# A change to a kernel

A Trainium2 kernel in Tile for eight cores. Each change is traced through the code before it is run; then its result is given, and at the end why.

## The inputs

From the reference program:

~~~python
D_MODEL = 1024
BATCH = 1
SEQ = 256
DEPTH = 1
DEC_BATCH = 1
DEC_SEQ = 2048
PAST_LEN = 128
GRID_W = 64
WIN_ROWS = 8
WIN_COLS = 16
NA_HEADS = 8
NA_HEAD_DIM = D_MODEL // 16
NA_WIDTH = NA_HEADS * NA_HEAD_DIM
F_GROUPS = 8
F_GROUP_DIM = D_MODEL // 16
F_WIDTH = F_GROUPS * F_GROUP_DIM
MIX_WIDTH = NA_WIDTH + F_WIDTH
IN_WIDTH = 4 * NA_WIDTH + 2 * F_WIDTH
Q_BLOCK_COLS = 16
N_COL_BLOCKS = GRID_W // Q_BLOCK_COLS
K_SLAB_COLS = 2 * Q_BLOCK_COLS
RMS_EPS = 1e-6
NEG_INF = -1e30
kernel_name = 'hybrid_na_fourier_encoder'
_drawn_inputs = setup_float32
def setup_float32(seed: int = 0) -> dict:
    key = jax.random.key(0)
    ks = jax.random.split(key, 12)
    f32 = jnp.float32
    nrm = lambda k, shp: jax.random.normal(k, shp, f32)
    return {
        'x_prompt': nrm(ks[0], (BATCH, SEQ, D_MODEL)),
        'x_sample': nrm(ks[1], (DEC_BATCH, DEC_SEQ, D_MODEL)),
        'w_in': nrm(ks[2], (DEPTH, D_MODEL, IN_WIDTH)) * D_MODEL ** -0.5,
        'rpb': nrm(ks[3], (DEPTH, NA_HEADS, 2 * WIN_ROWS - 1, 2 * WIN_COLS - 1)) * 0.5,
        'w_fourier': nrm(ks[4], (DEPTH, F_WIDTH, F_WIDTH)) * F_WIDTH ** -0.5,
        'b_fourier': nrm(ks[5], (DEPTH, F_WIDTH)) * 0.01,
        'g_pre': 1.0 + 0.1 * nrm(ks[6], (DEPTH, D_MODEL)),
        'g_na': 1.0 + 0.1 * nrm(ks[7], (DEPTH, NA_WIDTH)),
        'g_f': 1.0 + 0.1 * nrm(ks[8], (DEPTH, F_WIDTH)),
        'w_out': nrm(ks[9], (DEPTH, MIX_WIDTH, D_MODEL)) * MIX_WIDTH ** -0.5,
        'g_post': 1.0 + 0.1 * nrm(ks[10], (DEPTH, D_MODEL)),
    }
def setup_float32(seed=0):
    import zlib
    import numpy as np
    out = dict(_drawn_inputs(seed))
    spreads = {}
    factors = {'b_fourier': 7.811}
    for name, (base, spread) in spreads.items():
        noise = np.random.default_rng([zlib.crc32(name.encode()), seed]).standard_normal(out[name].shape)
        drawn = base * np.exp(spread * noise) if base else spread * noise
        out[name] = __import__('jax').numpy.asarray(drawn.astype(out[name].dtype))
    for name, factor in factors.items():
        out[name] = (out[name] * factor).astype(out[name].dtype)
    return out
def setup_inputs():
    return {k: jnp.asarray(v).astype(jnp.bfloat16) for k, v in setup_float32(0).items()}
~~~

## The kernel

This version passes the check below.

~~~python
import contextlib
import numpy as np
import ml_dtypes
from concourse import mybir
import concourse.bass as bass
from concourse.libnrt import get_dma_mask_from_physical, logical_to_physical_core_id
BF = mybir.dt.bfloat16
F32 = mybir.dt.float32
ALU = mybir.AluOpType
ACTF = mybir.ActivationFunctionType
EPS = 1e-6
BIG = 1e30
NWARM = 14
SW, SWP = 64, 128
NPA, NPP = 23 * SW, 7 * SWP
def input_shard_spec():
    c = ("core_a", "core_b", "hbm")
    return {
        "x_prompt": (None, c, None),
        "x_sample": (None, c, None),
        "rpb": (None, c, None, None),
    }
def phys_of(arm, r):
    lg = arm.logical - arm.logical % 8 + r
    return logical_to_physical_core_id(lg, 0, trn_type="TRN2")
def bf(a):
    return np.ascontiguousarray(a).astype(ml_dtypes.bfloat16)
def make_consts():
    c = np.arange(64)
    ang = 2 * np.pi * np.outer(c, c) / 64
    C, S = np.cos(ang), np.sin(ang)
    perm = np.array([4 * (n % 16) + n // 16 for n in range(64)])
    ch = np.zeros((128, 64))
    chan = np.zeros((16, 4), int)
    for i in range(16):
        for sl in range(2):
            t = 4 * i + 2 * sl
            if sl == 0 and i == 15:
                ch[:64, t], ch[:64, t + 1] = C[perm, 32], C[perm, 0]
                chan[i, 0], chan[i, 1] = 32, 0
            else:
                s_ = 2 * i + 2 if sl == 0 else 2 * i + 1
                ch[:64, t], ch[:64, t + 1] = C[perm, s_], S[perm, s_]
                chan[i, 2 * sl], chan[i, 2 * sl + 1] = s_, 64 - s_
    cp = np.array([chan[n % 16, n // 16] for n in range(64)])
    sc = 1.0 / np.sqrt(256 * 64)
    chp = np.zeros((128, 256))
    chp[:64] = np.concatenate([C[:, cp], S[:, cp], -S[:, cp], -C[:, cp]], 1)[perm] * sc
    k1 = np.arange(128)[None, :]
    s_ = np.arange(128)
    n1p = np.arange(128)[:, None]
    n1s = (s_ // 16 * 16 + s_ % 4 * 4 + s_ // 4 % 4)[:, None]
    G = np.zeros((128, 18, 2, 128))
    for n2 in range(18):
        if n2 < 16:
            a = 2 * np.pi * ((k1 * (16 * n1s + n2)) % 2048) / 2048
        else:
            a = 2 * np.pi * ((k1 * (2 * n1p + n2 - 16)) % 256) / 256
        G[:, n2, 0] = np.cos(a)
        G[:, n2, 1] = np.sin(a)
    W2 = np.zeros((2, 16, 2, 2, 2, 8, 2, 2, 2))
    for n2 in range(16):
        for k2 in range(16):
            a = 2 * np.pi * ((n2 * k2) % 16) / 16
            co, si = np.cos(a), np.sin(a)
            for last in range(2):
                for sl in range(2):
                    w = W2[last, n2, :, sl, :, k2 // 2, sl, :, k2 % 2]
                    if last and sl == 0:
                        w[0, 0, 0] = w[0, 1, 1] = co
                        w[1, 0, 0] = w[1, 1, 1] = -si
                    else:
                        w[0, 0, :] = co
                        w[1, 0, :] = -si
                        w[0, 1, 0], w[0, 1, 1] = -si, si
                        w[1, 1, 0], w[1, 1, 1] = -co, co
    W2 = W2.reshape(2, 128, 64) / np.sqrt(2048 * 64)
    ka = np.zeros((64, 8, 288))
    for R in range(8):
        for f in range(256):
            ka[(4 * R + f % 4) % 16, R, f] = 1
            ka[16 + f // 4 % 32, R, f] = 1
        for f in range(32):
            ka[R % 2 * 32 + f, R, 256 + f] = 1
    qa = np.zeros((64, 18, 128))
    inside = lambda start, n, m: [(start + d) % m for d in range(n)]
    for p in range(128):
        for j in range(4):
            for i in range(4):
                gr, qc = 8 * i + p // 64 * 4 + p % 4, 16 * j + p // 4 % 16
                qa[:48, 4 * j + i, p] = BIG
                qa[inside(min(max(gr - 4, 0), 24), 8, 16), 4 * j + i, p] = 0
                qa[[16 + m for m in inside(min(max(qc - 8, 0), 48), 16, 32)], 4 * j + i, p] = 0
        for a in range(2):
            ws = min(max(p % 64 - 8, 0), 48)
            qa[:, 16 + a, p] = BIG
            qa[ws:ws + 16, 16 + a, p] = 0
    small = np.concatenate([ch, chp, W2[0], W2[1], np.ones((128, 4))], 1)
    r = np.arange(128)
    mm = np.concatenate([r[:, None] % w == r[None, :] % w for w in (32, 64)], 1).astype(np.float32)
    return bf(np.eye(128)), bf(small), bf(G.reshape(128, 18 * 2 * 128)), mm, bf(ka.reshape(64, -1)), bf(qa.reshape(64, -1))
def kernel(tc, ins, outs):
    nc = tc.nc
    G8 = [list(range(8))]
    id_np, small_np, G_np, mm_np, ka_np, qa_np = make_consts()
    id_d = nc.inline_tensor(id_np, name="c_id")
    small_d = nc.inline_tensor(small_np, name="c_small")
    G_d = nc.inline_tensor(G_np, name="c_G")
    mm_d = nc.inline_tensor(mm_np, name="c_mm")
    ka_d = nc.inline_tensor(ka_np, name="c_ka")
    qa_d = nc.inline_tensor(qa_np, name="c_qa")
    NS = small_np.shape[1]
    xs, xp = ins["x_sample"][0], ins["x_prompt"][0]
    w_in = ins["w_in"][0]
    wov = ins["w_out"][0]
    padd = nc.dram_tensor("padd", [16 * (NPA + 1)], BF)
    paddP = nc.dram_tensor("paddP", [64 * (NPP + 1)], BF)
    ET = mybir.EngineType
    BQ, BK, BV, BZA, BU, BZF = 0, 512, 1024, 1536, 2048, 2560
    V, S, P, T = nc.vector, nc.scalar, nc.gpsimd, nc.tensor
    with contextlib.ExitStack() as st:
        pool = st.enter_context(tc.sbuf_pool(name="sb", bufs=1))
        wpool = st.enter_context(tc.sbuf_pool(name="wp", bufs=1))
        rot = st.enter_context(tc.sbuf_pool(name="rot", bufs=2))
        rot3 = st.enter_context(tc.sbuf_pool(name="rot3", bufs=3))
        pj_pool = st.enter_context(tc.psum_pool(name="pj", bufs=3))
        qk_pool = st.enter_context(tc.psum_pool(name="qk", bufs=2))
        py_pool = st.enter_context(tc.psum_pool(name="py", bufs=3))
        pj = lambda: pj_pool.tile([128, 512], F32, name="pj")
        py = lambda: py_pool.tile([128, 512], F32, name="py")
        nbank = [0]
        def bank():
            nbank[0] += 1
            return (pj, qk)[nbank[0] // 2 % 2]()
        qk = lambda: qk_pool.tile([128, 512], F32, name="qk")
        st.enter_context(tc.manual_schedule(engines={ET.PE, ET.Activation, ET.DVE, ET.Pool, ET.SP}))
        def sbt(shape, dt, name):
            return pool.tile(shape, dt, name=name)
        idt = sbt([128, 128], BF, "idt")
        ident = idt[:]
        small = sbt([128, NS], BF, "small")
        xn = sbt([128, 2, 1024], BF, "xn")
        xpn = sbt([32, 1024], BF, "xpn")
        rp = sbt([64, 465], BF, "rp")
        vt = sbt([16, 128], BF, "vt")
        gna = sbt([128, 4], BF, "gna")
        wuk, wqv = (wpool.tile([128, 16, 512], BF, name=n) for n in ("wuk", "wqv"))
        W = {BU: wuk[:, 0:8], BK: wuk[:, 8:16], BQ: wqv[:, 0:8], BV: wqv[:, 8:16]}
        W.update({b_: wpool.tile([128, 8, 512], BF, name=f"w{b_}")[:] for b_ in (BZA, BZF)})
        Gs = wpool.tile([128, 18, 2, 128], BF, name="Gs")
        wf = sbt([128, 4, 512], BF, "wf")
        wo = sbt([128, 8, 1024], BF, "wo")
        gpost = sbt([128, 512], BF, "gpost")
        xr = sbt([128, 4, 512], BF, "xr")
        gpostP = sbt([128, 256], BF, "gpostP")
        xrP = sbt([128, 256], BF, "xrP")
        mm_ = sbt([128, 256], F32, "mm_")
        chC, chP, W2, W2l = small[:, 0:64], small[:, 64:320], small[:, 320:384], small[:, 384:448]
        ones = small[:, 448:449]
        hT = sbt([128, 8, 288], BF, "hT")
        src = {t: sbt([128, 4, 288], BF, "s_" + t) for t in "kqv"}
        su, sup = sbt([128, 4, 256], BF, "su"), sbt([128, 4, 32], BF, "sup")
        kd, qd, vd = (sbt([128, 8, 288], BF, "d_" + t) for t in "kqv")
        q2 = sbt([128, 18, 128], BF, "q2")
        vp = sbt([128, 256], BF, "vp")
        us = wpool.tile([128, 8, 256], BF, name="us")
        up = sbt([128, 8, 32], BF, "up")
        zs = sbt([128, 8, 288], BF, "zs")
        vecs = sbt([128, 16], F32, "vecs")
        halfg = sbt([128, 8], F32, "halfg")
        nhalf = sbt([128, 1], F32, "nhalf")
        yT = sbt([64, 4, 8, 64], BF, "yT")
        yTP = sbt([64, 8, 32], BF, "yTP")
        yf_src = sbt([64, 16, 128], BF, "yf_src")
        yfP_src = sbt([64, 256], BF, "yfP_src")
        fx = sbt([128, 4, 256], BF, "fx")
        fxP = sbt([128, 4, 32], BF, "fxP")
        ya = sbt([128, 4, 4, 64], BF, "ya")
        yaP = sbt([128, 4, 32], BF, "yaP")
        pad = sbt([64, NPA + NPP], BF, "pad")
        raw = sbt([128, 16, SW], BF, "raw")
        raw2 = sbt([128, 4, 48, 4], BF, "raw2")
        rawP = sbt([128, 6, SWP], BF, "rawP")
        vS = sbt([128, 34, 64], BF, "vS")
        ssx = sbt([128, 4], F32, "ssx")
        inv = sbt([128, 4], F32, "inv")
        xsc = wpool.tile([128, 3, 1024], BF, name="xsc")
        warm = sbt([128, 512], BF, "warm")
        nc.sync.dma_start(out=xpn[:], in_=xp)
        for h in range(2):
            nc.sync.dma_start(out=xn[:, h], in_=xs.rearrange("(r h c) d -> h c r d", r=4, h=2)[h])
        nc.sync.dma_start(out=idt[:], in_=id_d[:])
        hold = [None]
        def load(out, in_):
            d = nc.sync.dma_start(out=out, in_=in_)
            if hold[0] is not None:
                tc.add_manual_dep(d.ins, hold[0].ins.name, mybir.DependencyInfo(mybir.DependencyClass.Sync, mybir.DependencyReason.DATA), reason="let the exchange go first")
                hold[0] = None
            return d
        def load_w(base, k0=0, k1=8):
            load(W[base][:, k0:k1], w_in.rearrange("(k p) n -> p k n", p=128)[:, k0:k1, base:base + 512])
        load_w(BU, 0, 4)
        nc.sync.dma_start(out=vt[0:8], in_=ins["g_pre"][0].rearrange("(k p) -> k p", p=128))
        nc.sync.dma_start(out=vt[8:12], in_=ins["b_fourier"][0].rearrange("(k p) -> k p", p=128))
        nc.sync.dma_start(out=vt[12:16], in_=ins["g_f"][0].rearrange("(k p) -> k p", p=128))
        load_w(BU, 4, 8)
        load_w(BK)
        nc.sync.dma_start(out=rp[:], in_=ins["rpb"][0].rearrange("a b c -> a (b c)").to_broadcast([64, 465]))
        load_w(BQ)
        nc.sync.dma_start(out=gna[:], in_=ins["g_na"][0].rearrange("(q j) -> q j", j=4))
        V.memset(warm[:], 0.0)
        actw = sbt([128, 1], F32, "actw")
        S.activation(out=actw[:], in_=warm[:, 0:1], func=ACTF.Exp)
        V.memset(nhalf[:], -0.5)
        P.memset(pad[:], 0.0)
        wps = py()
        for i in range(NWARM):
            T.matmul(wps[:], lhsT=warm[:, 0:128], rhs=warm[:], start=True, stop=True)
        def rsqrt(out, ss, n, Pn=128):
            t = rot3.tile([128, 1], F32, name="rs_t")
            V.tensor_scalar(out=t[:Pn], in0=ss, scalar1=1.0 / n, scalar2=EPS, op0=ALU.mult, op1=ALU.add)
            P.tensor_tensor(out=out, in0=t[:Pn], in1=nhalf[:Pn], op=ALU.pow)
        xt = [(xn[:, 0], 128), (xn[:, 1], 128), (xpn[:], 32)]
        ssh = sbt([128, 4], F32, "ssh")
        def rms(i):
            xa, Pn = xt[i]
            S.activation(out=xsc[:Pn, i, 0:512], in_=xa[:, 0:512], func=ACTF.Square, scale=1.0 / 32, accum_out=ssx[:Pn, i:i + 1])
            V.tensor_tensor_reduce(out=xsc[:Pn, i, 512:1024], in0=xa[:, 512:1024], in1=xa[:, 512:1024], scale=1.0 / 1024, scalar=EPS, op0=ALU.mult, op1=ALU.add, accum_out=ssh[:Pn, i:i + 1])
            P.tensor_tensor(out=ssx[:Pn, i:i + 1], in0=ssx[:Pn, i:i + 1], in1=ssh[:Pn, i:i + 1], op=ALU.add)
            P.tensor_tensor(out=inv[:Pn, i:i + 1], in0=ssx[:Pn, i:i + 1], in1=nhalf[:Pn], op=ALU.pow)
        for i in (2, 0, 1):
            rms(i)
        pv = qk()[:].bitcast(BF)
        phs = [pj()[:].bitcast(BF) for _ in range(3)]
        def xscale(i):
            xa, Pn = xt[i]
            V.tensor_scalar(out=xsc[:Pn, i], in0=xa, scalar1=inv[:Pn, i:i + 1], scalar2=None, op0=ALU.mult)
            for k in range(8):
                ph = phs[k // 3]
                o = (k % 3) * 288 + 128 * i
                T.transpose(ph[:, o:o + Pn], xsc[:Pn, i, k * 128:(k + 1) * 128], ident[:Pn, :Pn])
        xscale(0)
        xscale(2)
        T.transpose(pv[:, 0:16], vt[:], ident[0:16, 0:16])
        xscale(1)
        V.tensor_copy(out=vecs[:], in_=pv[:, 0:16])
        for k in range(8):
            pin = phs[k // 3][:, (k % 3) * 288:(k % 3 + 1) * 288]
            if k % 5 in (1, 3):
                S.activation(out=hT[:, k], in_=pin, func=ACTF.Copy, scale=vecs[:, k:k + 1])
            else:
                V.tensor_scalar(out=hT[:, k], in0=pin, scalar1=vecs[:, k:k + 1], scalar2=None, op0=ALU.mult)
        rpv = rp[:].rearrange("p (a b) -> p a b", b=31)
        V.tensor_scalar(out=pad[:, 0:NPA].rearrange("p (a b) -> p a b", b=SW)[:, 4:19, 16:47], in0=rpv, scalar1=-1.0, scalar2=None, op0=ALU.mult)
        V.tensor_scalar(out=pad[:, NPA:].rearrange("p (a b) -> p a b", b=SWP)[:, :, 48:79], in0=rpv[:, 4:11], scalar1=-1.0, scalar2=None, op0=ALU.mult)
        def loads_bias():
            load(padd[:].rearrange("(q n) -> q n", q=16)[:, 0:NPA], pad[0:16, 0:NPA])
            load(paddP[:].rearrange("(q n) -> q n", q=64)[:, 0:NPP], pad[:, NPA:])
            load(small[:], small_d[:])
            load_w(BV)
        def loads_raw():
            rawf = raw[:].rearrange("p a b -> p (a b)")[:, 0:15 * SW + 48]
            for R2 in range(2):
                load(rawf[64 * R2:64 * R2 + 64], bass.AP(padd, (7 - 4 * R2) * SW + 15, [[NPA, 16], [-SW, 4], [1, 15 * SW + 48]]))
            rawPf = rawP[:].rearrange("p a b -> p (a b)")[:, 0:5 * SWP + 64]
            for rr in range(2):
                load(rawPf[64 * rr:64 * rr + 64], bass.AP(paddP, (1 - rr) * SWP + 63, [[NPP, 64], [1, 5 * SWP + 64]]))
        def loads_G():
            load(Gs[:].rearrange("p a b c -> p (a b c)"), G_d[:])
        def loads_aug():
            load(kd[64:128].rearrange("p a b -> p (a b)"), ka_d[:])
            load(q2[64:128].rearrange("p a b -> p (a b)"), qa_d[:])
        def loads_zw():
            load_w(BZF)
            load_w(BZA)
            wfv = ins["w_fourier"][0].rearrange("(R c) n -> R c n", R=8)
            load(wf[:, 0], wfv[:, 2:33:2])
            load(wf[:, 1], wfv[:, 62:30:-2])
            load(wf[:, 2], wfv[:, 1:32:2])
            load(wf[:, 3], wfv[:, 63:32:-2])
            load(wf[15:128:16, 1], wfv[:, 0])
        def loads_out():
            load(wo[:, 4:8], wov[512:1024].rearrange("(k p) n -> p k n", p=128))
            load(wo[:, 0:4], wov[0:512].rearrange("(q j) n -> q j n", j=4))
            load(mm_[:], mm_d[:])
            for n in range(2):
                load(gpost[64 * n:64 * n + 64], ins["g_post"][:, 512 * n:512 * n + 512].to_broadcast([64, 512]))
                for r in range(4):
                    load(xr[64 * n + 16 * r:64 * n + 16 * r + 16], xs.rearrange("(r j c) d -> r c j d", r=4, j=4)[r, :, :, 512 * n:512 * n + 512])
            for g in range(4):
                load(gpostP[32 * g:32 * g + 32], ins["g_post"][:, 256 * g:256 * g + 256].to_broadcast([32, 256]))
                load(xrP[32 * g:32 * g + 32], xp[:, 256 * g:256 * g + 256])
        ev_n = [0]
        def evac(out, in_, scale=None):
            ev_n[0] += 1
            if ev_n[0] % 2:
                if scale is None:
                    V.tensor_copy(out=out, in_=in_)
                else:
                    V.tensor_scalar(out=out, in0=in_, scalar1=scale, scalar2=None, op0=ALU.mult)
            else:
                S.activation(out=out, in_=in_, func=ACTF.Copy, scale=1.0 if scale is None else scale)
        def reuse(name, shape=(128, 8, 512)):
            t = wpool.tile(list(shape), BF, name=name)
            return t[:].rearrange("p a b -> p (a b)")
        shared = [kd[:], qd[:], vd[:], us[:], up[:], fx[:], fxP[:]]
        with tc.collective(replica_groups=G8, shared_outs=shared, sems=7) as cc:
            def send(n, out, in_, pat, **kw):
                inc = cc.remote_dma_broadcast_einops(out, in_, remote_sem=cc.sems[n], rearrange=pat, **kw)
                hold[0] = cc.last_trigger
                cc.wait_inc(cc.sems[n], inc, acquire=[out])
            PAT = "R (S p) j f -> S (j p) R f"
            def proj(t, base, k_outer=False):
                if k_outer:
                    ps = [qk(), qk(), py(), py()]
                    for k in range(8):
                        for j in range(4):
                            T.matmul(ps[j][:, 0:288], lhsT=W[base][:, k, j:512:4], rhs=hT[:, k], start=(k == 0), stop=(k == 7))
                    for j in range(4):
                        evac(su[:, j].rearrange("p (a r b) -> p a b r", a=4, r=4), ps[j][:, 0:256].rearrange("p (a b r) -> p a b r", a=4, r=4))
                    for j in range(4):
                        evac(sup[:, j], ps[j][:, 256:288])
                else:
                    for j in range(4):
                        p = bank()
                        for k in range(8):
                            T.matmul(p[:, 0:288], lhsT=W[base][:, k, j:512:4], rhs=hT[:, k], start=(k == 0), stop=(k == 7))
                        evac(src[t][:, j], p[:, 0:288], -0.125 if t == "q" else None)
            loads_bias()
            loads_raw()
            loads_G()
            loads_aug()
            proj("u", BU, True)
            send(0, us[0:64], su[:], PAT, sizes={"S": 8})
            send(1, up[0:64], sup[:], PAT, sizes={"S": 8})
            P.memset(vd[64:128], 0.0)
            proj("k", BK)
            send(2, kd[0:64], src["k"][:], PAT, sizes={"S": 8})
            proj("q", BQ)
            send(3, qd[0:64], src["q"][:], PAT, sizes={"S": 8})
            P.tensor_copy(out=raw2[:].rearrange("p a t r -> p a r t"), in_=raw[:].rearrange("p (a r) t -> p a r t", r=4)[:, :, :, 0:48])
            proj("v", BV)
            hold[0] = None
            send(4, vd[0:64], src["v"][:], PAT, sizes={"S": 8})
            loads_zw()
            loads_out()
            P.tensor_copy(out=q2[0:64, 16:18].rearrange("p a (s f) -> p (a s) f", f=32), in_=qd[0:64, :, 256:288])
            for j in range(4):
                P.tensor_copy(out=q2[0:64, 4 * j:4 * j + 4].rearrange("p i (s f) -> p (i s) f", f=64), in_=qd[0:64, :, 64 * j:64 * j + 64])
            abyy = reuse("wuk", (128, 16, 512))
            AB = abyy[:, 0:1024].rearrange("p (a b) -> p a b", b=64)
            ABP = sbt([128, 2, 256], BF, "ABP")
            yy = abyy[:, 4096:8192]
            Yt = yy[:, 0:2048].rearrange("p (i n r c) -> p i n r c", i=16, n=16, r=2)
            YT = yy[:, 2048:4096].rearrange("p (a b) -> p a b", b=128)
            usf = us[:].rearrange("p a b -> p (a b)")
            upf = up[:].rearrange("p a b -> p (a b)")
            for g in range(2):
                p = bank()
                for e in range(8):
                    n2 = 8 * g + e
                    T.matmul(p[:, 64 * e:64 * e + 64], lhsT=usf[0:64, n2:2048:16], rhs=chC[0:64], start=True, stop=True)
                evac(AB[:, 8 * g:8 * g + 8], p[:].rearrange("p (a b) -> p a b", a=8))
            p = bank()
            for e in range(2):
                T.matmul(p[:, 256 * e:256 * e + 256], lhsT=upf[0:64, e:256:2], rhs=chP[0:64], start=True, stop=True)
            evac(ABP[:], p[:].rearrange("p (a b) -> p a b", a=2))
            for g in range(4):
                p = bank()
                for e in range(4):
                    n2 = 4 * g + e
                    o = p[:, 128 * e:128 * e + 128]
                    T.matmul(o[:, 0:64], lhsT=Gs[:, n2, 0], rhs=AB[:, n2], start=True, stop=True)
                    T.matmul(o[:, 64:128], lhsT=Gs[:, n2, 1], rhs=AB[:, n2], start=True, stop=True)
                pin = p[:].rearrange("p (n i c) -> p n i c", n=8, i=16)
                o = Yt[:, :, 4 * g:4 * g + 4].rearrange("p i n r c -> p (n r) i c")
                evac(o, pin)
            p = bank()
            o = p[0:64, 0:256]
            A0, B0, mB0 = ABP[:, 0, 0:64], ABP[:, 0, 64:128], ABP[:, 0, 128:192]
            A1, B1, mB1, mA1 = (ABP[:, 1, 64 * i:64 * i + 64] for i in range(4))
            for e, (la, lb) in enumerate(((A1, mB1), (mA1, B1))):
                for i, (l, g_) in enumerate(((A0, Gs[:, 16, 0]), (mB0, Gs[:, 16, 1]), (la, Gs[:, 17, 0]), (lb, Gs[:, 17, 1]))):
                    T.matmul(o[:, 128 * e:128 * e + 128], lhsT=l, rhs=g_, start=(i == 0), stop=(i == 3))
            evac(yfP_src[:], o)
            for g in range(2):
                p = bank()[:].bitcast(BF)
                for i in range(8):
                    T.transpose(p[:, 128 * i:128 * i + 128], Yt[:, 8 * g + i].rearrange("p a b c -> p (a b c)"), ident)
                evac(YT[:, 8 * g:8 * g + 8], p[:].rearrange("p (a b) -> p a b", b=128))
            for g in range(4):
                p = bank()
                ne = 4 if g < 3 else 3
                T.matmul(p[0:64, 0:128 * ne], lhsT=W2, rhs=YT[:, 4 * g:4 * g + ne], start=True, stop=True)
                if g == 3:
                    T.matmul(p[0:64, 384:512], lhsT=W2l, rhs=YT[:, 15], start=True, stop=True)
                evac(yf_src[:, 4 * g:4 * g + 4], p[0:64].rearrange("p (a b) -> p a b", b=128))
            send(5, fx[:].rearrange("p a b -> p (a b)").rearrange("p (a b) -> p a b", b=128), yf_src[:], "R (S j) i f -> S (R i) j f", sizes={"S": 8})
            send(6, fxP[:], yfP_src[:].rearrange("p (S f) -> p S f", S=8), "R (j p) S f -> S (R p) j f", sizes={"j": 4})
        CS = (0, 8, 24, 32)
        def vprompt():
            p = pj()[:].bitcast(BF)
            for a in range(2):
                T.matmul(p[:, 64 * a:64 * a + 64], lhsT=vp[:, 128 * a:128 * a + 128], rhs=ident[:, 0:64], is_transpose=True)
            V.tensor_copy(out=vS[:, 32:34, 0:64], in_=p[:, 0:128].rearrange("p (a b) -> p a b", b=64))
        vsp = {}
        def vs_pe(j):
            p = vsp[j] = pj()[:].bitcast(BF)
            for R in range(8):
                T.matmul(p[:, 64 * R:64 * R + 64], lhsT=vd[:, R, 4 * CS[j]:4 * CS[j] + 128], rhs=ident[:, 0:64], is_transpose=True)
        def vs_ev(j):
            S.activation(out=vS[:, 8 * j:8 * j + 8, 0:64], in_=vsp[j][:, 0:512].rearrange("p (a b) -> p a b", b=64), func=ACTF.Copy)
        rcs = [reuse(n, (128, 16, 512)).rearrange("p (r n) -> p r n", r=8) for n in ("wuk", "wqv")]
        rcP = reuse("us", (128, 8, 256)).rearrange("p (r n) -> p r n", r=8)
        def slot(c, r):
            if c == 4:
                return rcP[:, r]
            return rcs[c // 2][64 * (c % 2):64 * (c % 2) + 64, r]
        mine = [sbt([128, 512], BF, f"fin{c}") for c in range(4)] + [sbt([128, 256], BF, "finP")]
        ofs = reuse("xsc", (128, 3, 1024))
        of = [ofs[:, 512 * c:512 * c + 512] for c in range(4)] + [sbt([128, 256], F32, "ofP")[:]]
        inf = sbt([128, 5], F32, "inf")
        mf = sbt([128, 4, 288], BF, "mf")
        sqf = sbt([128, 4, 288], BF, "sqf")
        o1 = outs[1][0].rearrange("(R r j c) d -> j r c R d", R=8, r=4, j=4)
        o1own = outs[1][0].rearrange("(R r j c) d -> R j r c d", R=8, r=4, j=4)[0]
        o0 = outs[0][0].rearrange("(R t) (g n) -> g t R n", R=8, g=4)
        with tc.collective(replica_groups=G8, shared_outs=[ya[:], yaP[:], rcP] + rcs, sems=11) as cc:
            def send(n, out, in_, pat, **kw):
                inc = cc.remote_dma_broadcast_einops(out, in_, remote_sem=cc.sems[n], rearrange=pat, **kw)
                cc.wait_inc(cc.sems[n], inc, acquire=[out])
            def gather(c):
                per = 16 if c == 4 else 32
                for arm in tc.SwitchCoreId([ET.Pool], n=128):
                    r = arm.logical % 8
                    me, t = phys_of(arm, r), phys_of(arm, 0)
                    m = get_dma_mask_from_physical(me, t)
                    kw = dict(remote_sem=cc.sems[5 + c], local_sem=cc.sems[10], pid=t % 8, routing_id=arm.pa.rid, dma_engine_mask=m)
                    if c == 4:
                        cc.remote_dma(slot(c, r), mine[c][:], **kw)
                    elif r != 0:
                        for n in range(2):
                            cc.remote_dma(slot(c, r)[:, 512 * n:512 * n + 512], mine[c][64 * n:64 * n + 64], **kw)
                    if c == 3:
                        cc.wait_inc(cc.sems[10], (9 if r else 1) * bin(m).count("1"), acquire_for_writing=[t_[:] for t_ in mine], block_collective=True)
                    if r == 0:
                        cc.wait_inc(cc.sems[5 + c], (4 if c == 4 else 3) * per + 4 * per // 2, acquire=[slot(c, q) for q in range(0 if c == 4 else 1, 8)])
                for arm in tc.SwitchCoreId([ET.SP], n=128):
                    if arm.logical % 8 == 0:
                        if c < 4:
                            for n in range(2):
                                nc.sync.dma_start(out=o1own[c, :, :, 512 * n:512 * n + 512], in_=mine[c][64 * n:64 * n + 64])
                        for r in range(4):
                            if c == 4:
                                nc.sync.dma_start(out=o0[r], in_=rcP[32 * r:32 * r + 32])
                            else:
                                h = 64 * (c % 2) + 16 * r
                                nc.sync.dma_start(out=o1[c, r, :, 1:8], in_=rcs[c // 2][h:h + 16, 1:8])
            tiles = [("p", 0), ("p", 1)] + [("s", j, i) for j in range(4) for i in range(4)]
            NB = 3
            Pt = [sbt([128, 512], BF, f"P{i}") for i in range(NB)]
            state = {}
            def s_qk(i):
                t = tiles[i]
                ps = qk()
                if t[0] == "s":
                    _, j, ii = t
                    a, b = max(2 * ii - 1, 0), min(2 * ii + 3, 8)
                    ch0, t0 = (1 if ii == 0 else 0), (16, 8, 8, 0)[j]
                    n = 128 * (b - a)
                    bias = raw2[:, ch0:ch0 + b - a, t0:t0 + 32].rearrange("p a t r -> p a (t r)")
                    T.matmul(ps[:, 0:n], lhsT=q2[:, 4 * j + ii], rhs=kd[:, a:b, 4 * CS[j]:4 * CS[j] + 128], start=True, stop=True)
                    vsl = [8 * j + R for R in range(a, b)]
                    w = 128
                else:
                    n, w = 256, 64
                    bias = rawP[:, 2 - 2 * t[1]:6 - 2 * t[1], 0:64]
                    T.matmul(ps[:, 0:n], lhsT=q2[:, 16 + t[1]], rhs=kd[:, :, 256:288], start=True, stop=True)
                    vsl = [32, 33]
                state[i] = dict(n=n, vsl=vsl, ps=ps, bias=bias, w=w)
            def s_min(i):
                d = state[i]
                n, w, ps, bias = d["n"], d["w"], d["ps"], d["bias"]
                Lt = rot.tile([128, 512], F32, name="Lt")
                mn = rot3.tile([128, 1], F32, name="mn")
                g3 = lambda x: x[:, 0:n].rearrange("p (a b) -> p a b", b=w)
                V.tensor_tensor_reduce(out=g3(Lt), in0=g3(ps), in1=bias, scale=1.0, scalar=3e38, op0=ALU.add, op1=ALU.min, accum_out=mn[:])
                d.update(Lt=Lt, mn=mn)
            def s_exp(i):
                d = state[i]
                n = d["n"]
                rs = rot.tile([128, 1], F32, name="rs")
                S.activation(out=Pt[i % NB][:, 0:n], in_=d["Lt"][:, 0:n], func=ACTF.Exp, bias=d["mn"][:], scale=-1.0, accum_out=rs[:])
                d["rs"] = rs
            def s_norm(i, between):
                d = state[i]
                rr = rot.tile([128, 1], F32, name="rr")
                V.reciprocal(out=rr[:], in_=d["rs"][:])
                between()
                dg = d["dg"] = rot3.tile([128, 128], BF, name="dg")
                V.tensor_scalar(out=dg[:], in0=ident, scalar1=rr[:], scalar2=None, op0=ALU.mult)
            def s_pt(i):
                d = state[i]
                d["py"] = py()
                p = d["py"]
                for m in range(len(d["vsl"])):
                    T.matmul(p[:, 128 * m:128 * m + 128], lhsT=Pt[i % NB][:, 128 * m:128 * m + 128], rhs=d["dg"][:], start=True, stop=True)
                PT = d["PT"] = rot3.tile([128, 512], BF, name="PT")
                S.activation(out=PT[:, 0:d["n"]], in_=p[:, 0:d["n"]], func=ACTF.Copy)
            def s_pv(i):
                for x in (0, 1):
                    state[i - 1 + x]["y"] = state[i]["py"][64 * x:64 * x + 64, 0:128]
                for m in range(4):
                    for x in (0, 1):
                        d = state[i - 1 + x]
                        if m < len(d["vsl"]):
                            T.matmul(d["y"], lhsT=vS[:, d["vsl"][m]], rhs=d["PT"][:, 128 * m:128 * m + 128], start=(m == 0), stop=(m == len(d["vsl"]) - 1), tile_position=(0, 64 * x))
            def s_y(i):
                t, y = tiles[i], state[i]["y"]
                if t[0] == "s":
                    o = yT[:, t[1], 2 * t[2]:2 * t[2] + 2].rearrange("p a b -> p (a b)")
                else:
                    o = yTP[:, 4 * t[1]:4 * t[1] + 4].rearrange("p a b -> p (a b)")
                V.tensor_copy(out=o, in_=y)
                PA = "R (j p) S f -> S (R p) j f"
                if i == 1:
                    send(4, yaP[:], yTP[:], PA, sizes={"j": 4})
                elif t[0] == "s" and t[2] == 3:
                    send(t[1], ya[:, t[1]], yT[:, t[1]], PA, sizes={"j": 4})
            fd = {}
            def z_pe(m):
                p = fd["z", m] = pj()
                for k in range(8):
                    lw = W[BZA][:, k, m:512:4] if m < 4 else W[BZF][:, k, 128 * (m - 4):128 * (m - 4) + 128]
                    T.matmul(p[:, 0:288], lhsT=lw, rhs=hT[:, k], start=(k == 0), stop=(k == 7))
            def z_ev(m):
                p = fd["z", m]
                th = rot.tile([128, 288], BF, name="th")
                sg = rot.tile([128, 288], BF, name="sg")
                S.activation(out=th[:], in_=p[:, 0:288], func=ACTF.Tanh, scale=0.5)
                V.scalar_tensor_tensor(out=sg[:], in0=th[:], scalar=1.0, in1=p[:, 0:288], op0=ALU.add, op1=ALU.mult)
                g = halfg[:, 4 + m:5 + m] if m < 4 else halfg[:, m - 4:m - 3]
                if m < 4:
                    P.tensor_scalar(out=zs[:, m], in0=sg[:], scalar1=g, scalar2=None, op0=ALU.mult)
                else:
                    P.tensor_scalar(out=zs[:, m, 0:256].rearrange("p (a r c) -> p a r c", a=4, r=4), in0=sg[:, 0:256].rearrange("p (a c r) -> p a r c", a=4, r=4), scalar1=g, scalar2=None, op0=ALU.mult)
                    P.tensor_scalar(out=zs[:, m, 256:288], in0=sg[:, 256:288], scalar1=g, scalar2=None, op0=ALU.mult)
            def yf_pe(m):
                p = fd["f", m] = pj()
                for j in range(4):
                    T.matmul(p[:, 0:256], lhsT=wf[:, j, 128 * m:128 * m + 128], rhs=fx[:, j].rearrange("p (r a c) -> p a r c", r=4, a=4), start=(j == 0), stop=(j == 3))
                for j in range(4):
                    T.matmul(p[:, 256:288], lhsT=wf[:, j, 128 * m:128 * m + 128], rhs=fxP[:, j], start=(j == 0), stop=(j == 3))
            def yf_ev(m):
                p = fd["f", m]
                bfv = vecs[:, 8 + m:9 + m]
                V.scalar_tensor_tensor(out=mf[:, m], in0=p[:, 0:288], scalar=bfv, in1=zs[:, 4 + m], op0=ALU.add, op1=ALU.mult)
            def yf_late(m):
                S.activation(out=sqf[:, m], in_=fd["f", m][:, 0:288], func=ACTF.Square, bias=vecs[:, 8 + m:9 + m])
            def grp(c):
                return (4, 32, 256) if c == 4 else (2, 64, 512)
            def tok(t, j, c):
                return t[:, j, 256:288] if c == 4 else t[:, j, 64 * c:64 * c + 64]
            def mm_tok(p, lh, rhs, c, js=range(4)):
                G, nt, _ = grp(c)
                for j in js:
                    for g in range(G):
                        T.matmul(p[nt * g:nt * g + nt], lhsT=lh(j), rhs=rhs(j, g), start=(j == 0), stop=(j == 3), tile_position=(0, nt * g))
            def rs_n(out, in_, n):
                w = in_.shape[-1]
                t = rot3.tile([128, w], F32, name=f"rs{w}")
                V.tensor_scalar(out=t[:], in0=in_, scalar1=1.0 / n, scalar2=EPS, op0=ALU.mult, op1=ALU.add)
                P.tensor_tensor(out=out, in0=t[:], in1=nhalf[:].to_broadcast([128, w]), op=ALU.pow)
            def os_pe():
                p = fd["os"] = pj()
                for c in range(5):
                    mm_tok(p[:, c:c + 1], lambda j: tok(sqf, j, c), lambda j, g: ones, c)
            def os_ev():
                rs_n(inf[:], fd["os"][:, 0:5], 512)
            def of_pe(c, js=range(4)):
                w = grp(c)[2]
                if 0 in js:
                    fd["of", c] = pj()
                p = fd["of", c]
                mm_tok(p[:, 0:w], lambda j: tok(mf, j, c), lambda j, g: wo[:, 4 + j, w * g:w * g + w], c, js)
            def of_ev(c):
                w = grp(c)[2]
                S.activation(out=of[c], in_=fd["of", c][:, 0:w], func=ACTF.Copy, scale=inf[:, c:c + 1])
            fs = {}
            def fb(c):
                nt = grp(c)[1]
                sqa = rot3.tile([128, 4, 64], BF, name="sqa")
                ma = rot3.tile([128, 4, 64], BF, name="ma")
                fs[c] = dict(sq=sqa[:, :, 0:nt], ma=ma[:, :, 0:nt], ya=yaP[:] if c == 4 else ya[:, c])
                fq(c)
            def rc(t, c):
                return t if c == 4 else t.rearrange("p j (r c) -> p j c r", r=4)
            def cr(t, c):
                return t if c == 4 else t.rearrange("p j (c r) -> p j c r", r=4)
            def fa(c):
                d = fs[c]
                zv = zs[:, 0:4, 256:288] if c == 4 else zs[:, 0:4, 64 * c:64 * c + 64]
                V.tensor_tensor(out=rc(d["ma"], c), in0=cr(d["ya"], c), in1=cr(zv, c), op=ALU.mult)
            def fq(c):
                if c in (2, 3):
                    S.activation(out=rc(fs[c]["sq"], c), in_=cr(fs[c]["ya"], c), func=ACTF.Square)
                else:
                    P.tensor_tensor(out=rc(fs[c]["sq"], c), in0=cr(fs[c]["ya"], c), in1=cr(fs[c]["ya"], c), op=ALU.mult)
            def fs_pe(c):
                p = fs[c]["ps"] = (qk if c in (2, 3) else pj)()
                mm_tok(p[:, 0:1], lambda j: fs[c]["sq"][:, j], lambda j, g: ones, c)
                fs[c]["ina"] = rot.tile([128, 1], F32, name="ina")
            def fs_ev(c):
                rs_n(fs[c]["ina"][:], fs[c]["ps"][:, 0:1], 512)
            def fm_pe(c):
                w = grp(c)[2]
                p = fs[c]["pm"] = pj()
                mm_tok(p[:, 0:w], lambda j: fs[c]["ma"][:, j], lambda j, g: wo[:, j, w * g:w * g + w], c)
            def fm_o(c):
                d = fs[c]
                w = grp(c)[2]
                o = d["o"] = rot.tile([128, 512], F32, name="o")[:, 0:w]
                d["junk"] = rot.tile([128, 512], BF, name="junk")[:, 0:w]
                d["ss"] = rot.tile([128, 1], F32, name="ss")
                V.scalar_tensor_tensor(out=o, in0=d["pm"][:, 0:w], scalar=d["ina"][:], in1=of[c], op0=ALU.mult, op1=ALU.add)
            def fm_op(c, eng):
                d = fs[c]
                d["op"] = rot.tile([128, 512], F32, name="op")[:, 0:grp(c)[2]]
                eng.tensor_tensor(out=d["op"], in0=d["o"], in1=gpostP[:] if c == 4 else gpost[:], op=ALU.mult)
            def fm_ev(c):
                fm_o(c)
                fm_op(c, P)
            def fm_late(c):
                d = fs[c]
                h = 288 if c == 3 else grp(c)[2]
                S.activation(out=d["junk"][:, 0:h], in_=d["o"][:, 0:h], func=ACTF.Square, accum_out=d["ss"][:])
                if c == 3:
                    d["ss2"] = rot.tile([128, 1], F32, name="ss2")
                    V.tensor_tensor_reduce(out=d["junk"][:, h:512], in0=d["o"][:, h:512], in1=d["o"][:, h:512], scale=1.0, scalar=0.0, op0=ALU.mult, op1=ALU.add, accum_out=d["ss2"][:])
            def fr_bank(c):
                fs[c]["pr"] = (qk if c in (2, 3, 4) else pj)()
            def fr_pe(c):
                if "pr" not in fs[c]:
                    fr_bank(c)
                p = fs[c]["pr"]
                parts = ["ss", "ss2"] if c == 3 else ["ss"]
                for n in parts:
                    T.matmul(p[:, 0:1], lhsT=mm_[:, 0:128] if c == 4 else mm_[:, 128:256], rhs=fs[c][n][:], start=(n == "ss"), stop=(n == parts[-1]))
            def fr_ev(c):
                fs[c]["ino"] = rot.tile([128, 1], F32, name="ino")
                rs_n(fs[c]["ino"][:], fs[c]["pr"][:, 0:1], 1024)
            def fo(c):
                d = fs[c]
                V.scalar_tensor_tensor(out=mine[c][:], in0=d["op"], scalar=d["ino"][:], in1=xrP[:] if c == 4 else xr[:, c], op0=ALU.mult, op1=ALU.add)
                gather(c)
            V.tensor_scalar(out=halfg[:, 0:4], in0=vecs[:, 12:16], scalar1=0.5, scalar2=None, op0=ALU.mult)
            V.tensor_scalar(out=halfg[:, 4:8], in0=gna[:], scalar1=0.5, scalar2=None, op0=ALU.mult)
            nop = lambda *a: None
            FL = {"ra": (fr_bank, nop, nop), "z": (z_pe, z_ev, nop), "yf": (yf_pe, yf_ev, yf_late), "os": (os_pe, os_ev, nop), "of": (of_pe, nop, of_ev), "fq": (nop, fb, nop), "fa": (nop, fa, nop), "fs": (fs_pe, fs_ev, nop), "fm": (fm_pe, fm_ev, fm_late), "fr": (fr_pe, fr_ev, nop), "fo": (nop, fo, nop), "vs": (vs_pe, nop, vs_ev)}
            plan = """z4|z5|z6|z7|yf0|yf1 vs1|yf2|yf3 vs2|fq4 z0|z1 os|fq0 z2 vs3 fs4|z3 fs0|fa0 fa4 of0|fm0 fq1|fa1 ra0 of1 fr0|fs1 fo0 fm1|of4 fr1"""
            sched = {}
            for i, fl in enumerate(plan.split("|")):
                sched[i] = [(f.rstrip("01234567"), *(int(c) for c in f[-1:] if c.isdigit())) for f in fl.split()]
            NT = len(tiles)
            s_qk(0)
            for i in range(len(sched)):
                if i == 2:
                    V.tensor_copy(out=vp[:].rearrange("p (s f) -> p s f", f=32), in_=vd[:, :, 256:288])
                def ys():
                    if 0 <= i - 4 < NT and i % 2:
                        s_y(i - 5)
                        s_y(i - 4)
                if 0 <= i - 2 < NT:
                    s_norm(i - 2, ys)
                else:
                    ys()
                if i < NT:
                    s_min(i)
                post = sched.get(i - 1, [])
                for f in sorted(post, key=lambda f: f[0] == "fm"):
                    FL[f[0]][1](*f[1:])
                if 0 <= i - 1 < NT:
                    s_exp(i - 1)
                if 0 <= i - 3 < NT and i % 2 == 0:
                    s_pv(i - 3)
                for f in post:
                    if f[0] == "of":
                        of_ev(*f[1:])
                if 0 <= i - 2 < NT:
                    s_pt(i - 2)
                for f in post:
                    if f[0] != "of":
                        FL[f[0]][2](*f[1:])
                if i == 2:
                    vprompt()
                    vs_pe(0)
                    vs_ev(0)
                if i + 1 < NT:
                    s_qk(i + 1)
                for f in sched.get(i, []):
                    FL[f[0]][0](*f[1:])
            def warm_pe(n):
                p = py()
                for _ in range(n):
                    T.matmul(p[:], lhsT=warm[:, 0:128], rhs=warm[:], start=True, stop=True)
            s_norm(15, lambda: (s_y(12), s_y(13)))
            s_min(17)
            fr_ev(1)
            s_exp(16)
            s_exp(17)
            s_pt(15)
            of_ev(4)
            fm_pe(4)
            s_norm(16, nop)
            s_pt(16)
            of_pe(2, (0,))
            s_norm(17, nop)
            fb(2)
            s_pt(17)
            of_pe(2, (1,))
            fo(1)
            fm_o(4)
            fa(2)
            s_pv(15)
            of_pe(2, (2,))
            fs_pe(2)
            of_pe(2, (3,))
            fm_late(4)
            fm_op(4, P)
            s_y(14)
            s_y(15)
            fs_ev(2)
            s_pv(17)
            s_y(16)
            s_y(17)
            fm_pe(2)
            of_pe(3, (0,))
            fr_pe(4)
            of_pe(3, (1, 2, 3))
            of_ev(2)
            fm_o(2)
            fr_ev(4)
            fm_op(2, V)
            fm_late(2)
            warm_pe(1)
            fr_pe(2)
            warm_pe(1)
            fr_ev(2)
            fo(4)
            fb(3)
            fa(3)
            of_ev(3)
            fs_pe(3)
            fm_pe(3)
            fs_ev(3)
            fo(2)
            fm_o(3)
            fm_late(3)
            fm_op(3, P)
            fr_pe(3)
            fr_ev(3)
            fo(3)
~~~

## The check

Each version is built for the chip and then run in the instruction-level simulator with its race detector on. The run must end, and the outputs must be finite and agree with the reference within bounds. A version can fail by a data race, a semaphore race, a deadlock, NaN or inf, wrong values, a read of memory that it has not written, or a refusal by the build. The simulator fills memory that was never written with NaN and refuses most reads of bytes that still belong to an earlier tile. Tile gives a tile its slot at its first write; tiles of one tag take their slots in the order in which the code first writes them, while other ready work may be reordered; a deadlock over slots is found when the kernel is built. The race detector takes semaphore waits and drains, with what follows from them, as order. Queue order serves between TensorE's matmuls and transposes, except in the row-tile case below; on another engine it does not order a compute instruction's write after an earlier compute instruction's read, whatever the distance. It also counts as data races, when nothing orders them, two engines on one PSUM bank and 32-partition quadrant, reads included; two matmuls from different row tiles of one tiling mode into one bank and quadrant; and two Pool instructions in which different Q7 cores both read or both write the same 16 partitions, the cores being counted from each operand's start partition. A wait on an engine's compute instruction covers its earlier compute instructions. Most reads of SBUF or PSUM bytes last written under another tensor's name are refused, padding included.

## Change 1, to the kernel above

~~~diff
--- before.py
+++ after.py
@@ -10,7 +10,7 @@
 ACTF = mybir.ActivationFunctionType
 EPS = 1e-6
 BIG = 1e30
-NWARM = 14
+NWARM = 11
 SW, SWP = 64, 128
 NPA, NPP = 23 * SW, 7 * SWP
 def input_shard_spec():
@@ -142,7 +142,8 @@
         xn = sbt([128, 2, 1024], BF, "xn")
         xpn = sbt([32, 1024], BF, "xpn")
         rp = sbt([64, 465], BF, "rp")
-        vt = sbt([16, 128], BF, "vt")
+        vt, vt2 = sbt([8, 128], BF, "vt"), sbt([8, 128], BF, "vt2")
+        epst = sbt([128, 1], F32, "epst")
         gna = sbt([128, 4], BF, "gna")
         wuk, wqv = (wpool.tile([128, 16, 512], BF, name=n) for n in ("wuk", "wqv"))
         W = {BU: wuk[:, 0:8], BK: wuk[:, 8:16], BQ: wqv[:, 0:8], BV: wqv[:, 8:16]}
@@ -186,6 +187,7 @@
         inv = sbt([128, 4], F32, "inv")
         xsc = wpool.tile([128, 3, 1024], BF, name="xsc")
         warm = sbt([128, 512], BF, "warm")
+        nc.scalar.dma_start(out=vt[:], in_=ins["g_pre"][0].rearrange("(k p) -> k p", p=128))
         nc.sync.dma_start(out=xpn[:], in_=xp)
         for h in range(2):
             nc.sync.dma_start(out=xn[:, h], in_=xs.rearrange("(r h c) d -> h c r d", r=4, h=2)[h])
@@ -200,17 +202,17 @@
         def load_w(base, k0=0, k1=8):
             load(W[base][:, k0:k1], w_in.rearrange("(k p) n -> p k n", p=128)[:, k0:k1, base:base + 512])
         load_w(BU, 0, 4)
-        nc.sync.dma_start(out=vt[0:8], in_=ins["g_pre"][0].rearrange("(k p) -> k p", p=128))
-        nc.sync.dma_start(out=vt[8:12], in_=ins["b_fourier"][0].rearrange("(k p) -> k p", p=128))
-        nc.sync.dma_start(out=vt[12:16], in_=ins["g_f"][0].rearrange("(k p) -> k p", p=128))
+        nc.sync.dma_start(out=vt2[0:4], in_=ins["b_fourier"][0].rearrange("(k p) -> k p", p=128))
+        nc.sync.dma_start(out=vt2[4:8], in_=ins["g_f"][0].rearrange("(k p) -> k p", p=128))
         load_w(BU, 4, 8)
         load_w(BK)
         nc.sync.dma_start(out=rp[:], in_=ins["rpb"][0].rearrange("a b c -> a (b c)").to_broadcast([64, 465]))
         load_w(BQ)
         nc.sync.dma_start(out=gna[:], in_=ins["g_na"][0].rearrange("(q j) -> q j", j=4))
+        V.memset(epst[:], EPS)
         V.memset(warm[:], 0.0)
         actw = sbt([128, 1], F32, "actw")
-        S.activation(out=actw[:], in_=warm[:, 0:1], func=ACTF.Exp)
+        S.activation(out=actw[:], in_=epst[:], func=ACTF.Ln)
         V.memset(nhalf[:], -0.5)
         P.memset(pad[:], 0.0)
         wps = py()
@@ -226,10 +228,10 @@
             xa, Pn = xt[i]
             S.activation(out=xsc[:Pn, i, 0:512], in_=xa[:, 0:512], func=ACTF.Square, scale=1.0 / 32, accum_out=ssx[:Pn, i:i + 1])
             V.tensor_tensor_reduce(out=xsc[:Pn, i, 512:1024], in0=xa[:, 512:1024], in1=xa[:, 512:1024], scale=1.0 / 1024, scalar=EPS, op0=ALU.mult, op1=ALU.add, accum_out=ssh[:Pn, i:i + 1])
-            P.tensor_tensor(out=ssx[:Pn, i:i + 1], in0=ssx[:Pn, i:i + 1], in1=ssh[:Pn, i:i + 1], op=ALU.add)
-            P.tensor_tensor(out=inv[:Pn, i:i + 1], in0=ssx[:Pn, i:i + 1], in1=nhalf[:Pn], op=ALU.pow)
-        for i in (2, 0, 1):
-            rms(i)
+        def xinv(i):
+            Pn = xt[i][1]
+            S.activation(out=ssx[:Pn, i:i + 1], in_=ssx[:Pn, i:i + 1], func=ACTF.Ln, bias=ssh[:Pn, i:i + 1])
+            S.activation(out=inv[:Pn, i:i + 1], in_=ssx[:Pn, i:i + 1], func=ACTF.Exp, scale=-0.5)
         pv = qk()[:].bitcast(BF)
         phs = [pj()[:].bitcast(BF) for _ in range(3)]
         def xscale(i):
@@ -239,17 +241,24 @@
                 ph = phs[k // 3]
                 o = (k % 3) * 288 + 128 * i
                 T.transpose(ph[:, o:o + Pn], xsc[:Pn, i, k * 128:(k + 1) * 128], ident[:Pn, :Pn])
+        T.transpose(pv[:, 0:8], vt[:], ident[0:8, 0:8])
+        rms(2)
+        xinv(2)
+        rms(0)
+        xinv(0)
+        xscale(2)
+        rms(1)
+        xinv(1)
         xscale(0)
-        xscale(2)
-        T.transpose(pv[:, 0:16], vt[:], ident[0:16, 0:16])
+        V.tensor_copy(out=vecs[:, 0:8], in_=pv[:, 0:8])
         xscale(1)
-        V.tensor_copy(out=vecs[:], in_=pv[:, 0:16])
         for k in range(8):
             pin = phs[k // 3][:, (k % 3) * 288:(k % 3 + 1) * 288]
             if k % 5 in (1, 3):
                 S.activation(out=hT[:, k], in_=pin, func=ACTF.Copy, scale=vecs[:, k:k + 1])
             else:
                 V.tensor_scalar(out=hT[:, k], in0=pin, scalar1=vecs[:, k:k + 1], scalar2=None, op0=ALU.mult)
+        S.activation(out=actw[:], in_=epst[:], func=ACTF.Tanh)
         rpv = rp[:].rearrange("p (a b) -> p a b", b=31)
         V.tensor_scalar(out=pad[:, 0:NPA].rearrange("p (a b) -> p a b", b=SW)[:, 4:19, 16:47], in0=rpv, scalar1=-1.0, scalar2=None, op0=ALU.mult)
         V.tensor_scalar(out=pad[:, NPA:].rearrange("p (a b) -> p a b", b=SWP)[:, :, 48:79], in0=rpv[:, 4:11], scalar1=-1.0, scalar2=None, op0=ALU.mult)
@@ -331,6 +340,8 @@
             loads_G()
             loads_aug()
             proj("u", BU, True)
+            T.transpose(pv[:, 8:16], vt2[:], ident[0:8, 0:8])
+            V.tensor_copy(out=vecs[:, 8:16], in_=pv[:, 8:16])
             send(0, us[0:64], su[:], PAT, sizes={"S": 8})
             send(1, up[0:64], sup[:], PAT, sizes={"S": 8})
             P.memset(vd[64:128], 0.0)
@@ -632,23 +643,25 @@
                 fm_op(c, P)
             def fm_late(c):
                 d = fs[c]
-                h = 288 if c == 3 else grp(c)[2]
-                S.activation(out=d["junk"][:, 0:h], in_=d["o"][:, 0:h], func=ACTF.Square, accum_out=d["ss"][:])
                 if c == 3:
-                    d["ss2"] = rot.tile([128, 1], F32, name="ss2")
-                    V.tensor_tensor_reduce(out=d["junk"][:, h:512], in0=d["o"][:, h:512], in1=d["o"][:, h:512], scale=1.0, scalar=0.0, op0=ALU.mult, op1=ALU.add, accum_out=d["ss2"][:])
+                    V.tensor_tensor_reduce(out=d["junk"], in0=d["o"], in1=d["o"], scale=1.0, scalar=0.0, op0=ALU.mult, op1=ALU.add, accum_out=d["ss"][:])
+                else:
+                    S.activation(out=d["junk"], in_=d["o"], func=ACTF.Square, accum_out=d["ss"][:])
             def fr_bank(c):
                 fs[c]["pr"] = (qk if c in (2, 3, 4) else pj)()
             def fr_pe(c):
                 if "pr" not in fs[c]:
                     fr_bank(c)
                 p = fs[c]["pr"]
-                parts = ["ss", "ss2"] if c == 3 else ["ss"]
-                for n in parts:
-                    T.matmul(p[:, 0:1], lhsT=mm_[:, 0:128] if c == 4 else mm_[:, 128:256], rhs=fs[c][n][:], start=(n == "ss"), stop=(n == parts[-1]))
+                T.matmul(p[:, 0:1], lhsT=mm_[:, 0:128] if c == 4 else mm_[:, 128:256], rhs=fs[c]["ss"][:], start=True, stop=True)
             def fr_ev(c):
                 fs[c]["ino"] = rot.tile([128, 1], F32, name="ino")
-                rs_n(fs[c]["ino"][:], fs[c]["pr"][:, 0:1], 1024)
+                if c == 3:
+                    ln = rot.tile([128, 1], F32, name="ln")
+                    S.activation(out=ln[:], in_=fs[c]["pr"][:, 0:1], func=ACTF.Ln, scale=1.0 / 1024, bias=epst[:])
+                    S.activation(out=fs[c]["ino"][:], in_=ln[:], func=ACTF.Exp, scale=-0.5)
+                else:
+                    rs_n(fs[c]["ino"][:], fs[c]["pr"][:, 0:1], 1024)
             def fo(c):
                 d = fs[c]
                 V.scalar_tensor_tensor(out=mine[c][:], in0=d["op"], scalar=d["ino"][:], in1=xrP[:] if c == 4 else xr[:, c], op0=ALU.mult, op1=ALU.add)
@@ -738,6 +751,7 @@
             fr_pe(4)
             of_pe(3, (1, 2, 3))
             of_ev(2)
+            S.activation(out=actw[:], in_=epst[:], func=ACTF.Ln)
             fm_o(2)
             fr_ev(4)
             fm_op(2, V)
@@ -745,13 +759,14 @@
             warm_pe(1)
             fr_pe(2)
             warm_pe(1)
+            fb(3)
+            fa(3)
             fr_ev(2)
             fo(4)
-            fb(3)
-            fa(3)
             of_ev(3)
             fs_pe(3)
             fm_pe(3)
+            warm_pe(4)
             fs_ev(3)
             fo(2)
             fm_o(3)
~~~

### Trace

1. The hunks, in diff order.
- `NWARM` goes from 14 to 11.
- `vt` becomes [8,128]; `vt2` [8,128] and `epst` [128,1] are new.
- `g_pre` loads into `vt` from the Activation queue. The other two rows load into `vt2[0:4]` and `vt2[4:8]` from SP.
- `epst` is memset to EPS, and the dummy activation becomes Ln on `epst`.
- `rms` loses its two Pool operations; `xinv` computes Ln then Exp on ScalarE.
- The `vt` transpose moves to the front, writing `pv[:, 0:8]`. The order becomes xscale 2, 0, 1, and `vecs[:, 0:8]` is copied before `xscale(1)`.
- A dummy Tanh follows the hT evacuations.
- After `proj("u", BU, True)` come a transpose into `pv[:, 8:16]` and a copy to `vecs[:, 8:16]`. `pv` is of PSUM tag "qk", bufs=2.
- `fm_late(3)` and `fr_pe(3)` use one sum; `fr_ev(3)` uses Ln/Exp with a new rot tag "ln".
- In the tail: a dummy Ln, `fb(3)`/`fa(3)` moved before `fr_ev(2)`, and a `warm_pe(4)`.

2. `NWARM`: `wps` is written by 11 matmuls with start and stop and is never read. Only the count changes, so no value depends on it.

3. New loads. `vt` has all 8 rows written by one DMA. `vt2` has rows 0-3 and 4-7 written by two, so all 8 are filled before the transpose `T.transpose(pv[:, 8:16], vt2[:], ident[0:8, 0:8])`. `vt2` row k for k<4 is b_fourier and lands in vecs column 8+k, which `yf_ev` reads as `vecs[:, 8 + m:9 + m]`. Columns 12:16 hold g_f, which `halfg` reads. The layout matches the old one. The Trainium skill lets ACT issue plain DMAs as HWDGE, so `nc.scalar.dma_start` is legal.

4. `xinv`: is EPS counted once? `rms` gives ssx = the sum of squares of columns 0:512 over 1024 (scale 1/32, squared), and ssh carries `scalar=EPS` as its start, as before. Ln(ssx+ssh), then Exp of -0.5 times that, is (mean+EPS)^-0.5. `ssx` is read and rewritten in place over the same [Pn,1] column, element for element. The order between ACT instructions comes from Tile's dependency tracking. `inv[:Pn, i]` is written before `xscale(i)` reads it in each of the calls 2, 0, 1. For i=2 Pn=32, and all slices are cut to 32. The values are right.

5. hT: `phs` columns o = (k%3)*288 + 128*i; i=2 writes 256:288, i=0 writes 0:128, i=1 writes 128:256. All 288 columns are filled before the evacuations. `vecs[:, 0:8]` is copied before them, and the scales use k<8 only. In bf16 the largest column is 864, or 1728 bytes, under a 2 KiB bank. The transposes write even counts at word-aligned starts, as the skill's PSUM page wants.

6. The `pv` tile: does its new last use fit the "qk" tag? The qk tiles in order of first write:
- tile 1: `pv = qk()[:].bitcast(BF)`, first written by the early transpose to `pv[:, 0:8]`; slot 0.
- tile 2: `ps[0]` in `ps = [qk(), qk(), py(), py()]`, first written at k=0, j=0; slot 1.
- tile 3: `ps[1]`, first written at k=0, j=1. With bufs=2 it needs the slot of tile 1 or tile 2.

7. Which of those can be released first? Tile 2 is accumulated through k=7 (`stop=(k == 7)`) and then read by `evac`, all after k=0, j=1 on TensorE. Tile 1 is released when all its accessors are done, and these now include `T.transpose(pv[:, 8:16], ...)` and `V.tensor_copy(out=vecs[:, 8:16], ...)`. Both are written after the whole of `proj("u")`. Before the change, the last accessor was `V.tensor_copy(out=vecs[:], in_=pv[:, 0:16])`, ahead of the projection, so tile 3 took slot 0 without trouble.

8. Could the late transpose be pulled ahead of the blocked matmul? Its inputs, `vt2` and `ident`, do not depend on the projection, and it is not a first write. A free scheduler could therefore take it early. But the kernel enters `tc.manual_schedule(engines={ET.PE, ET.Activation, ET.DVE, ET.Pool, ET.SP})`, which names the TensorE stream, so the written order is kept there. The matmul to `ps[1]` at k=0 stands in front of the transpose on the same queue. It waits for slot 0; slot 0 waits for the transpose; the transpose waits behind the matmul. That is a cycle, present on every run, and the builder finds it while allocating slots. The one doubt is how strictly the manual order binds.

9. Could a third bank exist? PSUM pools are pj 3, qk 2 and py 3 = 8 banks of 2 KiB, which is all eight, so "qk" has exactly two.

10. Remaining places. `fm_late(3)`: one `V.tensor_tensor_reduce` over 512 columns into `ss`; `fr_pe(3)` uses it with start and stop. The sum equals the old ss+ss2. `fr_ev(3)` gives (sum/1024+EPS)^-0.5 with `bias=epst[:]`, written by the V memset at the top. PSUM is read by ScalarE, which is allowed.

11. `fb(3)` and `fa(3)` moved earlier read `ya[:, 3]`, acquired by the send inside `s_y(17)`, already issued. `sqa` and `ma` have three slots, and their earlier holders are consumed by `fs_pe` and `fm_pe` of c=0, 1, 4 and 2, which are ahead. `warm_pe(4)` takes a py slot. By then the earlier py tiles have been read by `s_y(16)` and `s_y(17)`, so a slot is free.

12. Weighing: the arithmetic hunks and tail moves hold. The fault met first is the slot cycle over tag "qk" at `ps[1]`, caused by the extended life of `pv`. The forecast is a deadlock found when the kernel is built, with a remaining chance that the transpose is scheduled ahead and the version passes.

Verdict before the run: it deadlocks (chance of passing: 14 in 100).

### Result

The version deadlocked.

~~~text
concourse.bass_interp.DeadlockException: Deadlock detected!
Tile qk_275 (needed by I-279, InstMatmult from kernel.py::327) is waiting for a slot of tag 'qk' (without tag= or offset=, a tile's tag is its name) of pool 'qk' (bufs=2); all of that tag's slots are held by qk_204, qk_274.
If the tiles on a line above must be live at the same time, raise bufs= for their tag or give some of them another tag.
Core 0, ins I-280, InstMatmult from kernel.py::327 deadlocked waiting for instruction I-279, InstMatmult from kernel.py::327 to start in instruction I-280
Core 0, ins I-281, InstMatmult from kernel.py::327 deadlocked waiting for instruction I-280, InstMatmult from kernel.py::327 to start in instruction I-281
Core 0, ins I-285, InstMatmult from kernel.py::327 deadlocked waiting for instruction I-281, InstMatmult from kernels/tile_own_a
~~~

## Trying a fix

Steps 6 to 8 found this cycle. Tile qk_275, needed by I-279, is the second projection tile, `ps[1]`; the holders qk_204 and qk_274 are, by write order, likely `pv` and `ps[0]`. The message's last line is cut. The late transpose needs its own bank after the projection.

~~~diff
--- before.py
+++ after.py
@@ -341,6 +341,7 @@
             loads_aug()
             proj("u", BU, True)
-            T.transpose(pv[:, 8:16], vt2[:], ident[0:8, 0:8])
-            V.tensor_copy(out=vecs[:, 8:16], in_=pv[:, 8:16])
+            pv2 = qk()[:].bitcast(BF)
+            T.transpose(pv2[:, 0:8], vt2[:], ident[0:8, 0:8])
+            V.tensor_copy(out=vecs[:, 8:16], in_=pv2[:, 0:8])
             send(0, us[0:64], su[:], PAT, sizes={"S": 8})
             send(1, up[0:64], sup[:], PAT, sizes={"S": 8})
~~~

With its last use at the copy of `vecs[:, 0:8]`, `pv` frees its slot before `ps[1]` needs it. The new tile takes the slot of `ps[0]` or of `ps[1]`, whose `evac` reads all stand ahead of the new copy, so no cycle is formed. The pools stay at eight banks. The tail's slots for "ino", "op", "qk" and "py" recount without a cycle. What remains is a second fault hidden behind a build that stopped early, in the tail reordering or the Ln and Exp path. Chance of passing: 86 in 100.

The patched version passed the check.

The pass confirms that the long life of `pv` was the fault. The patch cures it for the check and keeps the whole change; it gives up only the start of the late transpose before a "qk" slot is released. "needs its own bank after the projection" is too strong: by the code, moving the transpose and its copy above `proj("u", BU, True)` would also end `pv` early. That was not run, nor was the patched version on a chip.

## Why change 1 failed

A slot is held until the last accessor of its tile. With two slots, a tile used again on the same engine behind the opening of two newer ones that are open at once closes a cycle when that engine's queue order is fixed.

The passing kernel was protected by `V.tensor_copy(out=vecs[:], in_=pv[:, 0:16])`, which stood before the projection and was the last use of `pv`.

On a chip. The build stops while the instructions are being ordered, so no program exists and nothing reaches a chip.

The trace in hindsight. The forecast was right. Steps 6 to 8 decided it. Step 8's open doubt, "how strictly the manual order binds", is settled: the transpose was not pulled ahead of the blocked matmul. Step 11 is false where it says "the earlier py tiles have been read by `s_y(16)` and `s_y(17)`": the two py tiles directly before `warm_pe(4)` come from the two `warm_pe(1)` calls, which nothing reads; the `s_pt(15)` tile is read by `s_y(14)` and `s_y(15)`, and only the `s_pt(17)` tile by `s_y(16)` and `s_y(17)`. A slot is still free there, so its conclusion stands, and the patched version passed with that line in place.

To carry over. When a change gives a PSUM tile a later reader or writer, count the tiles of its tag first written in between on the hand-ordered engine: with bufs=2, two newer tiles open at once need both slots, so the older tile's last use must not stand behind the first write of the second.
